# A change to a kernel

A Trainium2 kernel in raw Bass. Each change is traced through the code before it is run; then its result is given, and at the end why.

## The inputs

From the reference program:

~~~python
D_MODEL = 2048
BATCH = 1
SEQ = 256
DEPTH = 2
GRID_W = 64
CTX_LEN = 256
HEAD_DIM = 128
AXIS_DIM = HEAD_DIM // 2
N_Q_HEADS = 8
N_KV_HEADS = 2
ATTN_W = N_Q_HEADS * HEAD_DIM
KV_W = N_KV_HEADS * HEAD_DIM
CONV_W = D_MODEL - ATTN_W
SHORT_K = 3
KV_LO = ATTN_W
KV_HI = ATTN_W + 2 * KV_W
EVEN_IN_W = KV_HI + 3 * CONV_W
HYENA_W = D_MODEL
FILTER_BANDS = 16
FILTER_EMB = 1 + 2 * FILTER_BANDS
FILTER_HIDDEN = 64
FILTER_MOD_SHIFT = 0.05
D_FF = 4 * D_MODEL
ROPE_THETA = 10000.0
Q_BLOCK = 128
EPS = 1e-6
N_EVEN = (DEPTH + 1) // 2
N_ODD = DEPTH // 2
LAST_CTX_READ = ((DEPTH - 1) // 2) * 2
kernel_name = 'hybrid_gqa_shortconv_hyena_dit'
~~~

The reference program's inputs, by name, type and shape:

~~~text
x: float32 [1, 256, 2048]
c: float32 [1, 2048]
ctx: float32 [1, 256, 2048]
c_ctx: float32 [2048]
mod_w: float32 [2, 2048, 12288]
mod_b: float32 [2, 12288]
norm_mix_g: float32 [2, 2048]
norm_ffn_g: float32 [2, 2048]
ffn_w1: float32 [2, 2048, 8192]
ffn_w2: float32 [2, 8192, 2048]
ev_w_in: float32 [1, 2048, 4608]
ev_q_norm: float32 [1, 128]
ev_k_norm: float32 [1, 128]
ev_conv_w: float32 [1, 3, 1024]
ev_w_out: float32 [1, 2048, 2048]
od_w_in: float32 [1, 2048, 6144]
od_conv_w: float32 [1, 3, 6144]
od_conv_b: float32 [1, 6144]
od_f_w1: float32 [1, 33, 64]
od_f_b1: float32 [1, 64]
od_f_freq: float32 [1, 64]
od_f_w2: float32 [1, 64, 64]
od_f_b2: float32 [1, 64]
od_f_w3: float32 [1, 64, 4096]
od_f_decay: float32 [1, 4096]
od_skip: float32 [1, 2048]
od_w_out: float32 [1, 2048, 2048]
final_g: float32 [2048]
~~~

## The kernel

This version passes the check below. Parts that the changes do not touch are left out, as marked.

~~~python
import math
from contextlib import ExitStack
import concourse.bass as bass
import numpy as np
from concourse import mybir
ALU = mybir.AluOpType
ACT = mybir.ActivationFunctionType
AX = mybir.AxisListType
F32 = mybir.dt.float32
F32R = mybir.dt.float32r
ds = bass.ds
P = 128
D_MODEL = 2048
T = 256
NCH = D_MODEL // P
# ... lines 16 to 27 left out
EPS = 1e-6
# ... lines 29 to 34 left out
U_EVOUT = 9
U_F0 = 13
U_D = 45
U_ODOUT = 57
U_F1 = 61
# ... lines 40 to 43 left out
MU_MIX = 4
MU_F0 = 12
# ... lines 46 to 48 left out
MU_F1 = 36
EIGHT = [(0, i) for i in range(8)]
def share(n, units, mods):
    return [(c // 8, c % 8) for c in range(n * mods * 8 // units, (n + 1) * mods * 8 // units)]
VEC = {}
# ... lines 54 to 57 left out
    VEC[_name] = (NVEC, _n)
    NVEC += _n
TAB = {}
NTAB = 0
for _name, _n in (("ident", 128), ("ones", 128), ("pick", 2)):
# ... lines 63 to 69 stand in the diff
class Steps:
    def __init__(self, eng, sem):
        self.eng, self.sem, self.base, self.n = eng, sem, 0, 0
    def done(self, ins):
        ins.then_inc(self.sem, 1)
        self.n += 1
        return self.base + self.n
    def wait(self, mark):
        self.eng.wait_ge(self.sem, mark)
    def last(self):
# ... lines 80 to 90 left out
        s.base, s.n = (i - self.start) * self.per + self.base0 if self.start else i * self.per + self.base0, 0
# ... lines 92 to 97 left out
        s.base, s.n = self.base0 + self.count * self.per, 0
        return r
def kernel_body(nc, x_in, ctx_in, vec_in, tab_in, fwd_in, rope_in, inv_in, small_in, fw3_in, decay_in,
                    mod_first, mod_rest, ffn_w1, ffn_w2, ev_w_in, ev_w_out, od_w_in, od_w_out, out):
    stack = ExitStack()
    with stack:
        def sb(name, shape, dt=F32):
            return stack.enter_context(nc.sbuf_tensor(name, shape, dt))
        def sem(name):
            return stack.enter_context(nc.semaphore(name))
        with ExitStack() as early:
            early_a = early.enter_context(nc.sbuf_tensor("early_a", [P, NCH, 2 * T], F32))
            early_b = early.enter_context(nc.sbuf_tensor("early_b", [P, NCH, 2 * T], F32))
            decay = early.enter_context(nc.sbuf_tensor("decay", [P, 2, D_MODEL], F32))
            fw3 = early.enter_context(nc.sbuf_tensor("fw3", [P, 2, D_MODEL], F32))
        act_a = sb("act_a", [P, NCH, 2 * T], F32R)
# ... lines 114 to 124 left out
        mv = sb("mv", [P, 192])
        mc = sb("mc", [P, 2, 32])
        silu = sb("silu", [P, 3, 32])
        gm = sb("gm", [P, NCH])
        gmc = sb("gmc", [P, NCH])
        summed = sb("summed", [P, 4, T + 2])
        worked = sb("worked", [P, 4, T])
        sq_sum = sb("sq_sum", [P, T])
        rstd = sb("rstd", [P, T])
        scr = sb("scr", [P, SCR])
        acc4 = stack.enter_context(nc.psum_tensor("acc", [P, 4, 512], F32))
# ... lines 136 to 142 stand in the diff
            return vec[:, o + a:o + a + (m if n is None else n)]
        ident = tab[:, 0:128]
        ones = tab[:, 128:256]
        pick = tab[:, 256:258]
# ... lines 147 to 180 left out
        EARLY, WIDE = m_slots(True), m_slots(False)
# ... lines 182 to 187 left out
        stat = sb("stat", [P, 6, 24])
        hstat = sb("hstat", [P, 8])
        def center_of(slot):
            return summed[:, slot, 1:T + 1]
# ... lines 192 to 198 stand in the diff
                     (ctx_raw, sq_sum, gmc, lambda k: mc[:, 1, k:k + 1], act_b, k))]
        consts_in = sem("consts_in")
        x_landed = sem("x_landed")
        ctx_landed = sem("ctx_landed")
# ... lines 203 to 214 left out
        psum_full = sem("psum_full")
        psum_free = sem("psum_free")
# ... lines 217 to 233 left out
        sq_act = sem("sq_act")
        sq_steps = sem("sq_steps")
        ms_full = sem("ms_full")
        var_ready = sem("var_ready")
        root_ready = sem("root_ready")
        diag_ready = sem("diag_ready")
        bc_full = sem("bc_full")
        rstd_ready = sem("rstd_ready")
# ... lines 242 to 281 left out
        out_ready = sem("out_ready")
# ... lines 283 to 285 left out
        def _(sp):
# ... lines 287 to 365 left out
            def mlp_mods(q, u, w_row, w2_row, mu, count, before):
                for n in range(8):
                    w, row, col = (ffn_w1, w_row, q * 2048) if n < 4 else (ffn_w2, q * 2048 + w2_row, 0)
                    unit(u + n, w, row, col + n % 4 * 512, mods(mu, share(n, 8, count)),
                         mods(mu, share(n - 1, 8, count)) if n else before)
# ... lines 371 to 398 left out
        def _(pe):
            def gemm(u, rhs, ready=None, mid=None, first=False, opening=False, closing=False, banks=acc):
# ... lines 401 to 405 left out
                def bank(ft):
                    if not first:
                        pe.wait_ge(psum_free, u * 4 + (ft - 3))
                for kg in range(4):
                    pe.wait_ge(hi_done, u * 4 + (kg + 1))
                    if ready is not None and not opening:
                        s, base, per = ready
# ... lines 413 to 426 left out
                    if opening:
                        s, base, per = ready
# ... lines 429 to 453 left out
            def gemm_wide(u, rhs, ready, banks, opening=False):
# ... lines 455 to 458 left out
                s, base, per = ready or (None, 0, 0)
                for kg in range(4):
                    pe.wait_ge(hi_done, u * 4 + (kg + 1))
                    if opening:
                        for kc in range(4):
                            pe.wait_ge(s, base + 4 * kg + kc + 1)
# ... lines 465 to 468 left out
                    else:
                        if ready is not None:
                            pe.wait_ge(s, base + per * 4 * (kg + 1))
# ... lines 472 to 487 left out
            def gemm_tokens(u, tiles, ready=None, late_mid=None):
                for kg in range(4):
                    pe.wait_ge(hi_done, u * 4 + (kg + 1))
                    if ready is not None:
                        s, base, per = ready
                        pe.wait_ge(s, base + per * 4 * (kg + 1))
# ... lines 494 to 501 left out
                    for bank, src, t in tiles:
                        for kc in range(4):
                            k = 4 * kg + kc
                            mm = pe.matmul(bank, src[:, k, t:t + P], w_lo[:, kg % 2, kc * 512:kc * 512 + 512],
                                           start=False, stop=(k == 15))
                        if kg == 3:
                            mm.then_inc(psum_full, 4 // len(tiles))
                    if kg < 3:
# ... lines 510 to 527 stand in the diff
                .then_inc(z_full, 1)
            pe.wait_ge(silu_ready, 1)
            pe.wait_ge(consts_in, 32)
            for i in range(4):
                for kc in range(4):
                    k = 4 * i + kc
                    mm = pe.matmul(aux[i][:, kc * P:kc * P + P], silu[:, 0, k:k + 1].to_broadcast([P, P]), ident,
# ... lines 535 to 537 left out
            pe.matmul(acc[3][0:FHID, 0:T], fw2, mlp_t[:, 2, :], start=True, stop=True).then_inc(z_full, 1)
# ... lines 539 to 561 left out
            def mod_turn(u):
                pe.wait_ge(row_copied, u + 1)
                if u >= 2:
                    pe.wait_ge(mc_ready, u - 1)
                    pe.wait_ge(rstd_ready, min(u - 1, 2))
# ... lines 567 to 578 left out
            for u in range(1, START):
# ... lines 580 to 588 left out
                else:
# ... lines 590 to 597 left out
                        mod_rows(u, 3)
                    else:
                        mod_rows(u, 3)
                        spectrum(j, (2,))
                        mod_turn(u)
# ... lines 603 to 613 stand in the diff
                pe.wait_ge(k_ready, 1)
                pe.wait_ge(psum_free, 4 * U_KV + 4)
                for g in range(N_KV):
                    for b in range(4):
                        mm = pe.transpose(acc[g][:, b * P:b * P + P], k_tok[:, b, g * P:g * P + P], ident)
                    mm.then_inc(kt_full, 1)
            def turn_queries(m, banks):
# ... lines 621 to 655 left out
            for i in range(2 * N_Q):
# ... lines 657 to 660 left out
                if i == 4:
                    turn_queries(1, aux[2:4])
# ... lines 663 to 666 left out
            pe.wait_ge(b_made, N_Q)
            for n in range(6):
                gemm_wide(U_CONV + n, act_a, None, BANKS[n % 2])
            for m in range(3):
# ... lines 671 to 677 stand in the diff
                              banks=BANKS[n % 2], opening=opening and n == 0)
                if closing:
                    pe.wait_ge(psum_free, u * 4 + 24)
                    gemm(u + 7, act_b, first=True, closing=True, banks=aux)
            mlp(0, U_F0, 32, 16, opening=True)
# ... lines 683 to 689 stand in the diff
                    for r in range(4):
                        mm = pe.matmul(aux[ct // 2][:, ct % 2 * T:ct % 2 * T + T], yf[:, r, ct * P:ct * P + P],
                                       inv[:, r, :], start=(r == 0), stop=(r == 3))
                    mm.then_inc(y_full, 1)
# ... lines 694 to 700 left out
            def hyena(j, first=False):
                for n in range(3):
                    gemm(j * 3 + (U_D + n), act_a, (normed, 48, 1),
                         mid=(None if first else (lambda: inverse(j - 1)), None, lambda: turn(j))[n],
                         opening=first and n == 0)
                pe.wait_ge(ut_ready, j * 2 + 2)
                for r in range(4):
                    for tt in range(2):
                        mm = pe.matmul(aux[r][:, :], fwd[:, tt, r * P:r * P + P], uT[:, tt, :],
# ... lines 710 to 713 left out
            with pe.Fori(1, 4) as j:
                hyena(j)
            gemm(U_ODOUT, act_b, (b_made, 80, 1), mid=lambda: inverse(3))
            for m in range(1, 3):
# ... lines 718 to 729 stand in the diff
            TT, TS, STT = dve.tensor_tensor, dve.tensor_scalar, dve.scalar_tensor_tensor
            def lo(u, kg, first=False):
                dve.wait_ge(hi_done, u * 4 + (kg + 1))
                if not first:
                    if kg == 1:
                        dve.wait_ge(psum_full, u * 4)
                    else:
                        dve.wait_ge(ws_free, u * 3 + (0, 0, 1, 2)[kg])
                TT(w_lo[:, kg % 2, :], w_raw[:, kg, :], w_hi[:, kg % 2, :].bitcast(F32), ALU.subtract)\
                    .then_inc(lo_done, 1)
            def mod_tiles(tiles, slots):
                for mu, i in tiles:
                    dve.wait_ge(m_landed[i % 4], mu * 32 + 16 * (i // 4 + 1))
# ... lines 743 to 745 left out
                    if i == 7:
                        dve.wait_ge(m_steps, mu * 8 + 8)
                        TT(m_part[:, 8:12], m_part[:, 0:8:2], m_part[:, 1:8:2], ALU.add).then_inc(m_pair, 1)
                        dve.wait_ge(m_pair, mu + 1)
                        TT(mv[:, ds(mu * 4 + 32, 4)], m_part[:, 8:12],
                           vec[:, ds(mu * 4 + (VEC["mod_b"][0] + 32), 4)], ALU.add).then_inc(mv_ready, 1)
            def body(u, fetched, post=None, mod=None, tiles=EIGHT, mid=None, last=False, slots=WIDE, closing=False):
                tiles = [] if mod is None else [(mod + m, i) for m, i in tiles]
                part = [tiles[len(tiles) * i // 4:len(tiles) * (i + 1) // 4] for i in range(4)]
                mod_tiles(part[0], slots)
                lo(u, 2)
                if mid:
                    mid()
                mod_tiles(part[1], slots)
                lo(u, 3)
                mod_tiles(part[2], slots)
                if not last:
                    lo(u + 1, 0)
                mod_tiles(part[3], slots)
                fetched()
                if not last and not closing:
                    lo(u + 1, 1)
                if post:
                    post()
            def fetch(u, ft, dst):
                dve.wait_ge(psum_full, u * 4 + (ft + 1))
                dve.tensor_copy(dst, acc[ft][:, 0:T]).then_inc(psum_free, 1)
# ... lines 773 to 780 left out
            def sums(u):
                for ft in range(4):
                    fetch(u, ft, center(ft))
            def all_sums(u, banks, low):
                dve.wait_ge(low_copied, low)
                TT(summed[:, :, 1:T + 1], banks[:, :, 0:T], summed[:, :, 1:T + 1], ALU.add).then_inc(psum_free, 4)
            def hidden(u, m, b):
                dve.wait_ge(psum_free, u * 4 + 4)
                for h in range(0, 4, 2):
                    c = summed[:, h:h + 2, 1:T + 1]
                    STT(out=worked[:, h:h + 2, :], in0=c, scalar=0.0, in1=c, op0=ALU.max, op1=ALU.mult).then_inc(b_val, 2)
# ... lines 792 to 795 left out
            def clear_squares(n17):
                dve.wait_ge(sq_steps, n17) if not (isinstance(n17, int) and n17 == 0) else None
                dve.memset(sq_sum[:, :], 0.0).then_inc(sq_steps, 1)
            def add_squares(step, sq, slots, src=worked):
                for i, slot in enumerate(slots):
                    dve.wait_ge(sq_act, sq + (i + 1))
                    dve.wait_ge(sq_steps, step + i)
                    TT(sq_sum[:, :], sq_sum[:, :], src[:, slot, :], ALU.add).then_inc(sq_steps, 1)
            def residual(u, m, gate, gates=None):
                if gates is not None:
                    dve.wait_ge(mv_ready, gates)
                for ft in range(4):
                    dve.wait_ge(psum_full, u * 4 + (ft + 1))
                    xc = x[:, ds(m * 4 + ft, 1), :].rearrange("p o t -> p (o t)")
                    STT(out=xc, in0=acc[ft][:, 0:T], scalar=mv[:, ds(m * 4 + (gate + ft), 1)], in1=xc,
                        op0=ALU.mult, op1=ALU.add).then_inc(psum_free, 1)
            def wide_residual(u, m, gate, xu, step, gates=None):
                if gates is not None:
                    dve.wait_ge(mv_ready, gates)
                for ft in range(4):
                    dve.wait_ge(psum_free, u * 4 + (ft + 1))
                    xc = x[:, m * 4 + ft, :]
                    STT(out=xc, in0=center(ft), scalar=mv[:, m * 4 + gate + ft:m * 4 + gate + ft + 1], in1=xc,
                        op0=ALU.mult, op1=ALU.add).then_inc(x_done, 1)
# ... lines 820 to 855 stand in the diff
                        if i >= 4:
                            dve.wait_ge(normed, base + i - 3)
                        STT(out=center(i % 4), in0=src[:, k, :], scalar=g[:, k:k + 1], in1=r[:, :],
                            op0=ALU.mult, op1=ALU.mult).then_inc(xn_ready, 1)
                    if i >= 2:
                        _, _, _, shift, dst, k = items[i - 2]
                        dve.wait_ge(nrm_hi, base + i - 1)
                        STT(out=dst[:, k, T:2 * T], in0=center((i - 2) % 4), scalar=shift(k),
                            in1=dst[:, k, 0:T].bitcast(F32), op0=ALU.add, op1=ALU.subtract).then_inc(normed, 1)
                    if i == 9 and between:
                        between()
            def gain(dst, scale, g):
                own.wait(own.done(STT(out=dst[:, :], in0=scale, scalar=1.0, in1=g, op0=ALU.add, op1=ALU.mult)))
            for tt in range(2):
                dve.memset(acc[tt][:, :], 0.0).then_inc(row_clear, 1)
# ... lines 871 to 873 left out
            own.wait(own.done(TS(silu[:, 2, :], silu[:, 1, :], 1.0, None, ALU.add)))
            own.wait(own.done(dve.reciprocal(silu[:, 1, :], silu[:, 2, :])))
            TT(silu[:, 0, :], vec[:, 0:32], silu[:, 1, :], ALU.mult).then_inc(silu_ready, 1)
            dve.wait_ge(silu_ready, 1)
            for layer in range(2):
                dve.wait_ge(z_full, layer + 1)
                z, k1, k2 = mlp_t[:, 0, :], mlp_t[:, 1, :], mlp_t[:, 3, :]
                own.wait(own.done(TS(z, acc[2 + layer][0:FHID, 0:T], vec[0:FHID, V("f_b%d" % (layer + 1))],
                                     vec[0:FHID, V("f_freq")], ALU.add, ALU.mult)))
                own.wait(own.done(TS(k1, z, 1 / TWO_PI, ROUND, ALU.mult, ALU.add)))
                own.wait(own.done(TS(k2, k1, ROUND, None, ALU.subtract)))
                for part in TWO_PI_PARTS:
                    own.wait(own.done(STT(out=z, in0=k2, scalar=-part, in1=z, op0=ALU.mult, op1=ALU.add)))
                TS(k1, z, -PI_IN, PI_IN, ALU.max, ALU.min).then_inc(arg_ready, 1)
            def first_modulation(u):
                c = START_COLS[u] * 4
                dve.wait_ge(row_turned, u + 1)
                TT(mc[:, :, c:c + 4], acc[2 + u % 2][:, 0:8].rearrange("p (f s) -> p s f", s=2),
                   v_("mod_b", c, 4).unsqueeze(1).to_broadcast([P, 2, 4]), ALU.add).then_inc(mc_ready, 1)
            def first_gains(g):
# ... lines 894 to 897 left out
                own.wait(own.done(STT(out=gmc[:, c], in0=mc[:, 1, 16 + 4 * g:20 + 4 * g], scalar=1.0,
                                      in1=v_("mix_g", 4 * g, 4), op0=ALU.add, op1=ALU.mult)))
            def windowed(j, tt):
# ... lines 901 to 904 left out
                for i in range(2):
                    mark = own.done(STT(out=filt[:, i, :], in0=win[:, tt, i, :], scalar=0.05, in1=aux[2 * tt + i][:, :],
                                        op0=ALU.add, op1=ALU.mult))
                own.wait(mark)
                own.done(TT(f_sum[:, tt, :], filt[:, 0, :], filt[:, 1, :], ALU.add))
                TT(f_dif[:, tt, :], filt[:, 0, :], filt[:, 1, :], ALU.subtract).then_inc(filt_made, 1)
# ... lines 911 to 917 left out
            norm(0, acc[2][:, 16:18])
            dve.wait_ge(bc_full, 1)
            squares_in(1)
            windowed(1, 0)
            first_modulation(1)
# ... lines 923 to 941 stand in the diff
                dve.wait_ge(stored, 64)
            def head_tables():
                own.wait(own.done(dve.memset(stat[:, 5, 8:16], -0.5)))
                dve.wait_ge(rope_landed, 16)
                by_tile = lambda ap: ap.rearrange("p (t d) -> p t d", t=2)
                for i, (k_table, q_table) in enumerate(((cos_k, cos_q), (sin_k, sin_q))):
                    gk, gq = (g[:, i * P:i * P + P].unsqueeze(1).to_broadcast([P, 2, P]) for g in (g_k, g_q))
                    own.wait(own.done(TT(by_tile(k_table), by_tile(q_table), gk, ALU.mult)))
                    own.wait(own.done(TT(by_tile(q_table), by_tile(q_table), gq, ALU.mult)))
            def rotated(val, tmp, cos, sin, heads, squared):
                for half in range(2):
# ... lines 953 to 955 left out
                    mark = own.done(TT(o, i, t.to_broadcast([P, heads, 2, 32]), ALU.mult))
                dve.wait_ge(hsq_ready, squared)
                own.wait(mark)
                by_head = val.rearrange("p (h d) -> p h d", h=heads)
                own.wait(own.done(TT(by_head, by_head, cos.unsqueeze(1).to_broadcast([P, heads, P]), ALU.mult)))
                return TT(val, val, tmp, ALU.add)
            def head_var(n):
                dve.wait_ge(hsq_ready, 8 * n + 8)
                c = slice(8 * n, 8 * n + 8)
                TS(stat[:, 1, c], stat[:, 0, c], 1.0 / HEAD_DIM, EPS, ALU.mult, ALU.add).then_inc(hvar_ready, 1)
# ... lines 966 to 971 left out
            def keys_scaled():
                own.wait(own.last())
                dve.wait_ge(hroot_ready, 1)
                for b in range(4):
                    for g in range(N_KV):
                        c = slice(g * P, g * P + P)
                        r = stat[:, 2, 2 * b + g:2 * b + g + 1]
                        if b < 2:
                            ins = TS(k_tok[:, b, c], k_tok[:, b, c], r, None, ALU.mult)
                        else:
                            ins = STT(out=k_tok[:, b, c], in0=k_tok[:, b, c], scalar=r, in1=g_k[:, 0:P], op0=ALU.mult, op1=ALU.mult)
                ins.then_inc(k_ready, 1)
# ... lines 984 to 989 left out
            def query_scales(m):
# ... lines 991 to 993 left out
                own.wait(own.done(TS(stat[:, 4, c], stat[:, 2, c], -SCALE, None, ALU.mult)))
# ... lines 995 to 1038 left out
            def conv(dst, src_ft, weights, bias):
# ... lines 1040 to 1046 left out
                for k, a in ((0, 0), (2, 2)):
                    marks = own.last() - 3
                    for ft in range(4):
                        own.wait(marks + ft)
                        own.done(STT(out=dst(ft), in0=summed[:, ft, a:a + T], scalar=vec[:, ds(weights(k) + ft, 1)],
                                     in1=dst(ft), op0=ALU.mult, op1=ALU.add))
            def gate_c(j):
                dve.wait_ge(low_copied, j * 12 + 4)
                TT(c_blk[:, :, :], BANKS[j][:, :, 0:T], summed[:, :, 1:T + 1], ALU.add).then_inc(psum_free, 4)
            def conv_u(j):
                u = j * 3 + (U_CONV + 1)
                dve.wait_ge(psum_free, u * 4 + 4)
                for ft in range(4):
                    mark = own.done(TT(center(ft), center(ft), c_blk[:, ft, :], ALU.mult))
                own.wait(mark)
                conv(lambda ft: y_blk[:, ft, :], None, lambda k: j * 4 + (VEC["ev_conv"][0] + 8 * k), None)
            def gate_b(j):
                u = j * 3 + (U_CONV + 2)
                own.wait(own.last())
                dve.wait_ge(psum_free, u * 4 + 4)
                for ft in range(4):
                    TT(worked[:, ft, :], center(ft), y_blk[:, ft, :], ALU.mult).then_inc(b_val, 1)
                low(lambda ft: ds(j * 4 + (8 + ft), 1), j * 4 + 8)
            for j in range(2):
                u, t = j * 3 + U_CONV, [share(j * 3 + n, 10, 8) for n in range(3)]
                body(u, lambda: gate_c(j), None, MU_MIX, t[0])
                body(u + 1, lambda: all_sums(u + 1, BANKS[(j + 1) % 2], j * 12 + 8), lambda: conv_u(j), MU_MIX, t[1])
                body(u + 2, lambda: all_sums(u + 2, BANKS[j], j * 12 + 12), lambda: gate_b(j), MU_MIX, t[2])
            clear_squares(34)
            dve.wait_ge(mv_ready, 4)
            for m in range(3):
# ... lines 1078 to 1088 stand in the diff
                    if n == 4:
                        clear_squares(step)
# ... lines 1091 to 1097 stand in the diff
                             mu, tiles)
                    else:
                        body(v, lambda: all_sums(v, BANKS[n % 2], q * 32 + low0 + n * 4 + 4), lambda: hidden(v, n, q * 16 + f0 + n * 4), mu, tiles)
            def mlp(q, u, layer, f0, xu, step, final=False):
                low = q * 32 + 132 + LOW_F0
                for m in range(4):
                    body(u + m, lambda: all_sums(u + m, BANKS[m % 2], low + m * 4 + 4), lambda: hidden(u + m, m, q * 16 + f0 + m * 4))
                clear_squares(step)
                gate = 80 + 96 * layer
                for m in range(3 if final else 4):
# ... lines 1108 to 1119 stand in the diff
                conv(dst, None, lambda k: j * 4 + (VEC["od_conv"][0] + 48 * k + col), j * 4 + (VEC["od_conv_b"][0] + col))
            def load_sums(u):
                dve.wait_ge(psum_free, u * 4 + 4)
            def x1_in(j):
                load_sums(j * 3 + U_D)
                od_conv(lambda ft: u_blk[:, ft, :], 16, j)
            def v_in(j):
                load_sums(j * 3 + (U_D + 1))
                od_conv(lambda ft: worked[:, ft, :], 32, j)
                marks = own.last() - 3
                for ft in range(4):
                    own.wait(marks + ft)
                    TT(u_blk[:, ft, :], u_blk[:, ft, :], worked[:, ft, :], ALU.mult).then_inc(u_ready, 1)
# ... lines 1133 to 1135 left out
            def product(j):
                dve.wait_ge(u_full, j * 4 + 4)
                flat = worked[:, :, :].rearrange("p f t -> p (f t)")
                for hf in range(2):
# ... lines 1140 to 1148 left out
                    own.wait(a)
                    own.done(TT(yf[:, hf, :], yf[:, hf, :], t0, ALU.subtract))
                    own.wait(b)
                    TT(yf[:, 2 + hf, :], yf[:, 2 + hf, :], t1, ALU.add).then_inc(yf_ready, 1)
            def convolved(j):
                for ct in range(4):
                    dve.wait_ge(y_full, j * 4 + (ct // 2 * 2 + 2))
                    mark = own.done(STT(out=center(ct), in0=u_blk[:, ct, :], scalar=vec[:, ds(j * 4 + (VEC["skip"][0] + ct), 1)],
                                        in1=aux[ct // 2][:, ct % 2 * T:ct % 2 * T + T], op0=ALU.mult, op1=ALU.add))
                for ct in range(4):
                    own.wait(mark - 3 + ct)
                    TT(worked[:, ct, :], center(ct), x0_blk[:, ct, :], ALU.mult).then_inc(b_val, 1)
                low(lambda ft: ds(j * 4 + ft, 1), j * 4 + 80)
            def hyena(j, first=False):
                for n, post in enumerate((x1_in, v_in, x0_in)):
                    body(j * 3 + (U_D + n), lambda: sums(j * 3 + (U_D + n)), lambda: post(j),
                         j + MU_D, share(n, 3, 1), slots=NARROW,
                         mid=None if n or first else (lambda: convolved(j - 1)))
                product(j)
# ... lines 1168 to 1193 stand in the diff
            def f(out_, in_, func, **kw):
                return act.activation(out_, in_, func, **kw)
            def hi(u, kg, first=False):
                act.wait_ge(landed[kg], u * 16 + (16 * START + 16))
                if not first:
                    act.wait_ge(hi_used, u * 4 + (kg - 1))
                    act.wait_ge(lo_done, u * 4 + (kg - 1))
                f(w_hi[:, kg % 2, :], w_raw[:, kg, :], ACT.Copy).then_inc(hi_done, 1)
            def low_halves(u, banks):
                act.wait_ge(psum_full, u * 4 + 4)
                f(summed[:, :, 1:T + 1], banks[:, :, T:2 * T], ACT.Copy).then_inc(low_copied, 4)
            def body(u, evac=None, mid=None, late_mid=None, last=False, closing=False, banks=None, turned=None):
                hi(u, 2)
                if mid:
                    mid()
                hi(u, 3)
                if late_mid:
                    late_mid()
                if not last:
                    hi(u + 1, 0)
                    if banks is not None:
                        low_halves(u, banks)
                    if turned:
                        turned()
                    if not closing:
# ... lines 1219 to 1226 stand in the diff
                    f(act_b[:, dst(ft), 0:T], worked[:, ft, :], ACT.Copy).then_inc(b_hi, 1)
            def squares(u, m):
                for ft in range(4):
                    act.wait_ge(psum_free, u * 4 + (ft + 1))
                    f(worked[:, ft, :], x[:, ds(m * 4 + ft, 1), :].rearrange("p o t -> p (o t)"), ACT.Square)\
                        .then_inc(sq_act, 1)
            def wide_squares(m, done):
                for ft in range(4):
                    act.wait_ge(x_done, done + (ft + 1))
                    f(worked[:, ft, :], x[:, m * 4 + ft, :], ACT.Square).then_inc(sq_act, 1)
# ... lines 1237 to 1239 left out
            def hidden_high(m, val):
                for h in range(0, 4, 2):
                    act.wait_ge(b_val, val + (h + 2))
                    f(act_b[:, m * 4 + h:m * 4 + h + 2, 0:T], worked[:, h:h + 2, :], ACT.Copy).then_inc(b_hi, 2)
            def norm_root(n):
                act.wait_ge(var_ready, n + 1)
                f(stat[:, 1, 0:2], stat[:, 0, 0:2], ACT.Sqrt).then_inc(root_ready, 1)
# ... lines 1247 to 1255 stand in the diff
                    f(dst[:, k, 0:T], summed[:, i % 4, 1:T + 1], ACT.Identity, bias=shift(k)).then_inc(nrm_hi, 1)
            act.wait_ge(consts_in, 32)
            f(silu[:, 1, :], vec[:, 0:32], ACT.Exp, scale=-1.0).then_inc(expc, 1)
            act.wait_ge(arg_ready, 1)
            f(mlp_t[:, 2, :], mlp_t[:, 1, :], ACT.Sin).then_inc(sin_done, 1)
            for i in range(4):
                act.wait_ge(silu_full, i + 1)
                f(wide[:, i * 512:i * 512 + 512], aux[i][:, :], ACT.Copy).then_inc(silu_wide, 1)
# ... lines 1264 to 1267 left out
            def row_copy(u):
# ... lines 1269 to 1271 left out
                f(rows[:, u % 2, :], acc[u % 2][:, :], ACT.Copy).then_inc(row_copied, 1)
            def windows(j):
                own.wait(own.done(f(decay[:, :, j * 512:j * 512 + 512], decay[:, :, j * 512:j * 512 + 512], ACT.Abs)))
                for tt in range(2):
                    if j:
                        act.wait_ge(filt_made, j * 2 + (tt - 1))
                    for i in range(2):
                        ins = f(win[:, tt, i, :], decay[:, i, j * 512:j * 512 + 512], ACT.Exp,
                                scale=v_("minus_t", 2 * tt + i, 1))
                    ins.then_inc(win_ready, 1)
            def spectrum_out(j, parts=range(4)):
                for r in parts:
# ... lines 1284 to 1286 left out
                    f(kout[r], aux[r][:, :], ACT.Copy).then_inc(kout_ready, 1)
# ... lines 1288 to 1290 left out
            def squares_in(n):
                src = (x, ctx_raw)[n]
                act.wait_ge((x_landed, ctx_landed)[n], 16)
                for k in range(NCH):
                    if k >= 4 or n:
                        act.wait_ge(sq_steps, 17 * n + k - 2 if k >= 4 else 17)
                    f(sq_early[:, k % 4, :], src[:, k, :], ACT.Square).then_inc(sq_act, 1)
# ... lines 1298 to 1378 left out
            def head_high(h):
                act.wait_ge(o_full, h + 1)
                f(act_b[:, h, 0:T], acc[2 + h % 2][:, 0:T], ACT.Copy).then_inc(b_hi, 1)
# ... lines 1382 to 1397 left out
            for j in range(2):
# ... lines 1399 to 1401 left out
                body(u + 2, lambda: high(lambda ft: ds(j * 4 + (8 + ft), 1), j * 4), banks=BANKS[j])
            for m in range(3):
                body(m + U_EVOUT, lambda: wide_squares(m, m * 4), banks=BANKS[m % 2])
            body(U_EVOUT + 3, lambda: squares(U_EVOUT + 3, 3), closing=True)
            def mlp(q, u, v0, done, closing=False, last=False):
                for m in range(4):
                    body(u + m, lambda: hidden_high(m, q * 16 + v0 + m * 4), banks=BANKS[m % 2])
                for m in range(3 if closing else 4):
# ... lines 1410 to 1421 stand in the diff
            def turned(j):
                for tt in range(2):
                    act.wait_ge(ut_full, j * 2 + (tt + 1))
                    f(uT[:, tt, :], aux[tt][:, :], ACT.Copy).then_inc(ut_ready, 1)
            def hyena(j, first=False):
                for n in range(3):
                    body(j * 3 + (U_D + n), mid=None if n or first else (lambda: y_high(j - 1)),
# ... lines 1429 to 1433 left out
                    .then_inc(k_landed[1], 16)
            hyena(0, True)
            with act.Fori(1, 4) as j:
                hyena(j)
            body(U_ODOUT, lambda: squares(U_ODOUT, 0), mid=lambda: y_high(3))
# ... lines 1439 to 1452 stand in the diff
                pool.wait_ge(hvar_ready, n + 1)
                c = slice(8 * n, 8 * n + 8)
                pool.tensor_tensor(stat[:, 2, c], stat[:, 1, c], stat[:, 5, 8:16], ALU.pow).then_inc(hroot_ready, 1)
def constants():
# ... lines 1457 to 1476 left out
    for a, pos in enumerate((row, col)):
        an = (pos[None, :] * freq[:, None]).astype(f4)
        for half in range(2):
            lo = a * axis + half * q
# ... lines 1481 to 1506 left out
    for tt in range(2):
# ... lines 1508 to 1536 left out
~~~

## The check

Each version is built for the chip and then run in the instruction-level simulator with its race detector on. The run must end, and the outputs must be finite and agree with the reference within bounds. A version can fail by a data race, a semaphore race, a deadlock, NaN or inf, wrong values, a read of memory that it has not written, or a refusal by the build. The simulator fills memory that was never written with NaN and refuses most reads of bytes that still belong to an earlier tile. The race detector takes semaphore waits and drains, with what follows from them, as order. Queue order serves between TensorE's matmuls and transposes, except in the row-tile case below; on another engine it does not order a compute instruction's write after an earlier compute instruction's read, whatever the distance. It also counts as data races, when nothing orders them, two engines on one PSUM bank and 32-partition quadrant, reads included; two matmuls from different row tiles of one tiling mode into one bank and quadrant; and two Pool instructions in which different Q7 cores both read or both write the same 16 partitions, the cores being counted from each operand's start partition. A wait on an engine's compute instruction covers its earlier compute instructions. Most reads of SBUF or PSUM bytes last written under another tensor's name are refused, padding included.

## Change 1, to the kernel above

~~~diff
--- before.py
+++ after.py
@@ -63,7 +63,7 @@
     TAB[_name] = (NTAB, _n)
     NTAB += _n
 SCR = 7168
-NORM_STEPS = (17, 34, 51, 119, 136, 204)
+NORM_STEPS = (17, 34, 47, 111, 124, 188)
 TWO_PI_PARTS = (6.28125, 0.0019350051879882812, 3.0199159795074593e-07)
 ROUND = 1.5 * 2.0 ** 23
 PI_IN = 3.1415925
@@ -136,7 +136,7 @@
         aux4 = stack.enter_context(nc.psum_tensor("aux", [P, 4, 512], F32))
         acc, aux = ([four[:, i, :] for i in range(4)] for four in (acc4, aux4))
         BANKS = (acc4, aux4)
-        NORM_BANKS = {2: acc, 3: acc, 4: acc, 5: acc}
+        norm_sum, norm_row = aux4[:, 0:4:2, 0], aux[1][:, 0:T]
         k_dram = nc.dram_tensor("k_freq", [4, P, 4, 512], F32, kind="Internal").ap()
         def v_(name, a=0, n=None):
             o, m = VEC[name]
@@ -192,7 +192,7 @@
         def V(name):
             return slice(VEC[name][0], VEC[name][0] + 1)
         def x_items(shift):
-            return [(x, rstd, gm, lambda k: mv[:, shift + k:shift + k + 1], act_a, k) for k in range(NCH)]
+            return [(x, norm_row, gm, lambda k: mv[:, shift + k:shift + k + 1], act_a, k) for k in range(NCH)]
         def ctx_items(g):
             return [i for k in range(4 * g, 4 * g + 4) for i in
                     ((x, rstd, gm, lambda k: mc[:, 0, k:k + 1], act_a, k),
@@ -510,18 +510,25 @@
                         mm.then_inc(ws_free, 1)
                     if kg == 2 and late_mid:
                         late_mid()
-            def norm_sums(n, bank, a):
+            def norm_sums(n, sums, last=None):
+                def add(src, start, stop):
+                    for tt in range(2):
+                        mm = pe.matmul(sums[tt], src[:, tt * P:tt * P + P], ones[:, 0:1],
+                                       start=start, stop=stop)
+                    return mm
                 pe.wait_ge(sq_steps, NORM_STEPS[n])
-                for tt in range(2):
-                    mm = pe.matmul(bank[:, a + tt:a + tt + 1], sq_sum[:, tt * P:tt * P + P], ones[:, 0:1],
-                                   start=True, stop=True)
+                mm = add(sq_sum, True, last is None)
+                if last is not None:
+                    for ft in range(4):
+                        pe.wait_ge(sq_act, 4 * last + 33 + ft)
+                        mm = add(worked[:, ft, :], False, ft == 3)
                 mm.then_inc(ms_full, 1)
             def norm_spread(n, out_):
                 pe.wait_ge(diag_ready, n + 1)
                 pe.matmul(out_, ones, sq_sum[:, :], start=True, stop=True).then_inc(bc_full, 1)
-            def norm(n):
-                norm_sums(n, NORM_BANKS[n][0], 0)
-                norm_spread(n, NORM_BANKS[n][1][:, 0:T])
+            def norm(n, last):
+                norm_sums(n, [aux[0][:, 0:1], aux[2][:, 0:1]], last)
+                norm_spread(n, norm_row)
             pe.wait_ge(row_clear, 2)
             pe.wait_ge(small_landed, 16)
             pe.matmul(acc[2][0:FHID, 0:T], feats[:, T:T + FHID], feats[:, 0:T], start=True, stop=True)\
@@ -603,11 +610,11 @@
                         spectrum(j, (3,))
                 if u == 1:
                     pe.wait_ge(mc_ready, 1)
-                    norm_sums(0, acc[2], 16)
+                    norm_sums(0, [acc[2][:, 16:17], acc[2][:, 17:18]])
                     norm_spread(0, acc[2][:, T:2 * T])
                 if u == 2:
                     pe.wait_ge(mc_ready, 2)
-                    norm_sums(1, acc[3], 16)
+                    norm_sums(1, [acc[3][:, 16:17], acc[3][:, 17:18]])
             pe.wait_ge(mc_ready, START)
             pe.wait_ge(kout_ready, 16)
             def turn_keys():
@@ -671,7 +678,7 @@
                 gemm_wide(m + U_EVOUT, act_b, (b_made, 0, 1), BANKS[m % 2])
             pe.wait_ge(psum_free, 4 * (U_EVOUT + 2))
             gemm(U_EVOUT + 3, act_b, first=True, closing=True, banks=aux)
-            norm(2)
+            norm(2, 3)
             def mlp(q, u, n_in, v, opening=False, closing=False):
                 for n in range(7 if closing else 8):
                     gemm_wide(u + n, *((act_a, (normed, n_in, 1)) if n < 4 else (act_b, (b_made, v, 1))),
@@ -683,7 +690,7 @@
             for q in range(1, 3):
                 mlp(q, q * 8 + U_F0, 32, q * 16 + 16)
             mlp(3, 24 + U_F0, 32, 64, closing=True)
-            norm(3)
+            norm(3, 19)
             def inverse(j):
                 pe.wait_ge(yf_ready, j * 2 + 2)
                 for ct in range(4):
@@ -718,12 +725,12 @@
                 gemm_wide(m + U_ODOUT, act_b, None, BANKS[m % 2])
             pe.wait_ge(psum_free, 4 * (U_ODOUT + 2))
             gemm(U_ODOUT + 3, act_b, first=True, closing=True, banks=aux)
-            norm(4)
+            norm(4, 23)
             mlp(0, U_F1, 64, 96, opening=True)
             for q in range(1, 3):
                 mlp(q, q * 8 + U_F1, 64, q * 16 + 96)
             mlp(3, 24 + U_F1, 64, 144, closing=True)
-            norm(5)
+            norm(5, 39)
         @block.vector
         def _(dve):
             own = Steps(dve, dve_s)
@@ -820,36 +827,28 @@
                 x_squares(xu, step)
             def x_squares(xu, step):
                 add_squares(step, xu * 4 + 32, range(4))
-            def closing_residual(u, m, gate, xu, step, banks=acc):
-                def add(i):
-                    dve.wait_ge(sq_act, xu * 4 + (33 + i))
-                    dve.wait_ge(sq_steps, step + i)
-                    TT(sq_sum[:, :], sq_sum[:, :], worked[:, i, :], ALU.add).then_inc(sq_steps, 1)
+            def closing_residual(u, m, gate, banks=acc):
                 for ft in range(4):
                     dve.wait_ge(psum_full, u * 4 + (ft + 1))
                     xc = x[:, m * 4 + ft, :]
                     STT(out=xc, in0=banks[ft][:, 0:T], scalar=mv[:, m * 4 + gate + ft:m * 4 + gate + ft + 1], in1=xc,
                         op0=ALU.mult, op1=ALU.add).then_inc(psum_free, 1)
-                    if ft:
-                        add(ft - 1)
-                add(3)
-            def root(src, n):
-                dve.wait_ge(ms_full, n)
-                s = [stat[:, i, 0:2] for i in range(6)]
-                TS(s[0], src, 1.0 / D_MODEL, EPS, ALU.mult, ALU.add).then_inc(var_ready, 1)
-                dve.wait_ge(root_ready, n)
-                own.wait(own.done(dve.reciprocal(s[2], s[1])))
-                own.wait(own.done(TT(s[3], s[2], s[2], ALU.mult)))
-                own.wait(own.done(TT(s[4], s[3], s[0], ALU.mult)))
-                own.wait(own.done(TS(s[5], s[4], -0.5, 1.5, ALU.mult, ALU.add)))
-                own.wait(own.done(TT(s[3], s[2], s[5], ALU.mult)))
             def norm(n, sums=None):
-                root(NORM_BANKS[n][0][:, 0:2] if sums is None else sums, n + 1)
+                dve.wait_ge(ms_full, n + 1)
+                var, half, root, inverse, step, fix = (stat[:, i, 0:2] for i in (0, 4, 1, 2, 3, 5))
+                TS(var, norm_sum if sums is None else sums, 1.0 / D_MODEL, EPS, ALU.mult, ALU.add).then_inc(var_ready, 1)
+                dve.wait_ge(var_ready, n + 1)
+                own.wait(own.done(TS(half, var, -0.5, None, ALU.mult)))
+                dve.wait_ge(root_ready, n + 1)
+                own.wait(own.done(dve.reciprocal(inverse, root)))
+                own.wait(own.done(TT(step, half, inverse, ALU.mult)))
                 for tt in range(2):
-                    ins = TS(sq_sum[:, tt * P:tt * P + P], ident, stat[:, 3, tt:tt + 1], None, ALU.mult)
+                    mark = own.done(TS(fix[:, tt:tt + 1], step[:, tt:tt + 1], inverse[:, tt:tt + 1], 1.5, ALU.mult, ALU.add))
+                for tt in range(2):
+                    own.wait(mark - 1 + tt)
+                    ins = TS(sq_sum[:, tt * P:tt * P + P], ident, inverse[:, tt:tt + 1], fix[:, tt:tt + 1], ALU.mult, ALU.mult)
                 ins.then_inc(diag_ready, 1)
-            def modulate(base, items, n_rstd, between=None):
-                dve.wait_ge(rstd_ready, n_rstd)
+            def modulate(base, items, between=None):
                 for i in range(len(items) + 2):
                     if i < len(items):
                         src, r, g, _, dst, k = items[i]
@@ -923,19 +922,20 @@
             windowed(1, 1)
             first_gains(0)
             norm(1, acc[3][:, 16:18])
-            modulate(0, ctx_items(0), 2)
+            dve.wait_ge(rstd_ready, 2)
+            modulate(0, ctx_items(0))
             first_modulation(2)
             for j in range(2, 4):
                 windowed(j, 0)
                 first_modulation(2 * j - 1)
                 first_gains(j - 1)
                 windowed(j, 1)
-                modulate(8 * j - 8, ctx_items(j - 1), 2)
+                modulate(8 * j - 8, ctx_items(j - 1))
                 first_modulation(2 * j)
             first_modulation(START - 1)
             first_gains(3)
             lo(0, 0, True)
-            modulate(24, ctx_items(3), 2)
+            modulate(24, ctx_items(3))
             lo(0, 1, True)
             dve.wait_ge(normed, 32)
             for stored in k_stored:
@@ -1078,11 +1078,12 @@
                 v = m + U_EVOUT
                 body(v, lambda: all_sums(v, BANKS[m % 2], m * 4 + 28), lambda: wide_residual(v, m, 32, m, m * 4 + 35),
                      MU_MIX, share(m + 6, 10, 8))
-            body(U_EVOUT + 3, lambda: closing_residual(U_EVOUT + 3, 3, 32, 3, 47, aux), None, MU_MIX, share(9, 10, 8), closing=True)
+            body(U_EVOUT + 3, lambda: closing_residual(U_EVOUT + 3, 3, 32, aux), None, MU_MIX, share(9, 10, 8), closing=True)
             def next_input(n, base, layer, shift, g, u):
                 gain(gm, mv[:, shift + 16:shift + 32], v_(g, 16 * layer, 16))
                 norm(n)
-                modulate(base, x_items(shift), n + 1, lambda: lo(u, 1))
+                dve.wait_ge(bc_full, n + 1)
+                modulate(base, x_items(shift), lambda: lo(u, 1))
             def mlp_mods(q, u, layer, f0, mu, count, first_gate, xu, step, closing=False):
                 low0 = 132 * layer + LOW_F0
                 for n in range(8):
@@ -1091,7 +1092,7 @@
                     v, tiles = u + n, share(n, 8, count)
                     gate = 80 + 96 * layer
                     if n == 7 and closing:
-                        body(v, lambda: closing_residual(v, 3, gate, xu + 3, step + 13, aux), None, mu, tiles, closing=True)
+                        body(v, lambda: closing_residual(v, 3, gate, aux), None, mu, tiles, closing=True)
                     elif n >= 4:
                         body(v, lambda: all_sums(v, BANKS[n % 2], q * 32 + low0 + n * 4 + 4),
                              lambda: wide_residual(v, n - 4, gate, xu + (n - 4), step + (n * 4 - 15), first_gate + n - 3),
@@ -1108,12 +1109,12 @@
                     body(u + m + 4, lambda: all_sums(u + m + 4, BANKS[m % 2], low + m * 4 + 20),
                          lambda: wide_residual(u + m + 4, m, gate, xu + m, step + m * 4 + 1))
                 if final:
-                    body(u + 7, lambda: closing_residual(u + 7, 3, gate, xu + 3, step + 13, aux), last=True)
+                    body(u + 7, lambda: closing_residual(u + 7, 3, gate, aux), last=True)
             dve.wait_ge(mv_ready, 12)
             next_input(2, 32, 0, 48, "ffn_g", U_F0)
             with own.loop(3, 0) as q:
-                mlp_mods(q, q * 8 + U_F0, 0, 16, q * 5 + MU_F0, 5, MU_F0, q * 4 + 4, q * 17 + 51)
-            mlp_mods(3, 24 + U_F0, 0, 16, 15 + MU_F0, 5, MU_F0, 16, 102, closing=True)
+                mlp_mods(q, q * 8 + U_F0, 0, 16, q * 5 + MU_F0, 5, MU_F0, q * 4 + 4, q * 17 + 47)
+            mlp_mods(3, 24 + U_F0, 0, 16, 15 + MU_F0, 5, MU_F0, 16, 98, closing=True)
             dve.wait_ge(mv_ready, MU_D)
             next_input(3, 48, 1, 96, "mix_g", U_D)
             def od_conv(dst, col, j):
@@ -1168,26 +1169,26 @@
             hyena(0, True)
             with own.loop(3, 50, 1) as j:
                 hyena(j)
-            clear_squares(119)
+            clear_squares(111)
             gate = 96 + 32
-            body(U_ODOUT, lambda: residual(U_ODOUT, 0, gate), lambda: x_squares(20, 120), mid=lambda: convolved(3))
+            body(U_ODOUT, lambda: residual(U_ODOUT, 0, gate), lambda: x_squares(20, 112), mid=lambda: convolved(3))
             for m in range(1, 3):
                 v = m + U_ODOUT
                 body(v, lambda: all_sums(v, BANKS[m % 2], m * 4 + LOW_F0 + 124),
-                     lambda: wide_residual(v, m, gate, m + 20, m * 4 + 120))
-            body(U_ODOUT + 3, lambda: closing_residual(U_ODOUT + 3, 3, gate, 23, 132, aux), closing=True)
+                     lambda: wide_residual(v, m, gate, m + 20, m * 4 + 112))
+            body(U_ODOUT + 3, lambda: closing_residual(U_ODOUT + 3, 3, gate, aux), closing=True)
             dve.wait_ge(mv_ready, MU_F1)
             next_input(4, 64, 1, 144, "ffn_g", U_F1)
-            mlp_mods(0, U_F1, 1, 96, MU_F1, 4, MU_F1, 24, 136)
+            mlp_mods(0, U_F1, 1, 96, MU_F1, 4, MU_F1, 24, 124)
             with own.loop(2, 0, 1) as q:
-                mlp(q, q * 8 + U_F1, 1, 96, q * 4 + 24, q * 17 + 136)
-            mlp(3, 24 + U_F1, 1, 96, 36, 51 + 136, final=True)
+                mlp(q, q * 8 + U_F1, 1, 96, q * 4 + 24, q * 17 + 124)
+            mlp(3, 24 + U_F1, 1, 96, 36, 51 + 124, final=True)
             norm(5)
-            dve.wait_ge(rstd_ready, 6)
+            dve.wait_ge(bc_full, 6)
             for n in range(4):
                 dve.wait_ge(scaled_ready, 4 * n + 4)
                 four = scr[:, 1024 * n:1024 * n + 1024].rearrange("p (k t) -> p k t", k=4)
-                TT(four, four, rstd[:, :].unsqueeze(1).to_broadcast([P, 4, T]), ALU.mult).then_inc(out_ready, 4)
+                TT(four, four, norm_row.unsqueeze(1).to_broadcast([P, 4, T]), ALU.mult).then_inc(out_ready, 4)
         @block.scalar
         def _(act):
             own = Steps(act, act_s)
@@ -1219,8 +1220,6 @@
                         hi(u + 1, 1)
                 if evac:
                     evac()
-                if closing and not last:
-                    hi(u + 1, 1)
             def high(dst, val):
                 for ft in range(4):
                     act.wait_ge(b_val, val + (ft + 1))
@@ -1247,9 +1246,9 @@
             def norm_spread(n, dst, src):
                 act.wait_ge(bc_full, n + 1)
                 f(dst[:, :], src, ACT.Copy).then_inc(rstd_ready, 1)
-            def norm(n, dst):
+            def norm(n, u):
                 norm_root(n)
-                norm_spread(n, dst, NORM_BANKS[n][1][:, 0:T])
+                hi(u, 1)
             def modulate(base, items):
                 for i, (_, _, _, shift, dst, k) in enumerate(items):
                     act.wait_ge(xn_ready, base + i + 1)
@@ -1410,12 +1409,12 @@
                     body(u + m + 4, lambda: (wide_squares(m, done + m * 4), scaled(m) if last else None), banks=BANKS[m % 2])
                 if closing:
                     body(u + 7, lambda: squares(u + 7, 3), last=last, closing=True)
-            norm(2, rstd)
+            norm(2, U_F0)
             modulate(32, x_items(48))
             with act.Fori(0, 3) as q:
                 mlp(q, q * 8 + U_F0, 8, q * 16 + 12)
             mlp(3, 24 + U_F0, 8, 60, closing=True)
-            norm(3, rstd)
+            norm(3, U_D)
             modulate(48, x_items(96))
             def y_high(j):
                 high(lambda ft: ds(j * 4 + ft, 1), j * 4 + 72)
@@ -1439,14 +1438,13 @@
             for m in range(1, 3):
                 body(m + U_ODOUT, lambda: wide_squares(m, m * 4 + 68), banks=BANKS[m % 2])
             body(U_ODOUT + 3, lambda: squares(U_ODOUT + 3, 3), closing=True)
-            norm(4, rstd)
+            norm(4, U_F1)
             modulate(64, x_items(144))
             with act.Fori(0, 3) as q:
                 mlp(q, q * 8 + U_F1, 88, q * 16 + 80)
             mlp(3, 24 + U_F1, 88, 128, closing=True, last=True)
             norm_root(5)
             scaled(3)
-            norm_spread(5, rstd, NORM_BANKS[5][1][:, 0:T])
         @block.gpsimd
         def _(pool):
             for n in range(3):
~~~

### Trace

1. The hunks in order.
- NORM_STEPS: entries 2 to 5 become 47, 111, 124, 188.
- Names: NORM_BANKS goes. `norm_sum = aux4[:, 0:4:2, 0]` (column 0 of banks aux[0] and aux[2]) and `norm_row = aux[1][:, 0:T]` arrive. x_items uses norm_row in place of rstd.
- PE norm_sums: an fp32 sum over sq_sum plus four `worked` slots, gated by sq_steps then sq_act. The target for norms 2 to 5 is aux[0]/aux[2] column 0; the spread goes to aux[1].
- PE norm calls: `last` = 3, 19, 23, 39. Norms 0 and 1 keep acc[2]/acc[3] columns 16 and 17.
- DVE: closing_residual loses its four adds into sq_sum, root is folded into norm, and modulate loses its rstd_ready wait. Callers wait rstd_ready 2 or bc_full.
- DVE step constants are shifted, and the final product reads norm_row.
- ACT: hi(u+1, 1) leaves the closing body for norm. The rstd copy is dropped for norms 2 to 5.

2. sq_steps counts. clear_squares(34) gives 35. wide_residual for m = 0, 1, 2 starts at 35, 39, 43 and ends at 47, equal to NORM_STEPS[2]. The q loop starts at 47, 64, 81, each trip being 1 + 16 = 17, and ends at 98. The closing chunk adds 1 + 12, giving 111. ODOUT: clear 112, then 116, 120, 124. F1: 124 + 51 = 175, plus 13 = 188. Every constant matches.

3. sq_act counts. Norms 0 and 1 give 32. Output chunks 0 to 2 bring 44, and chunk 3 gives 45 to 48. PE waits 4*3 + 33 + ft = 45..48. For last = 19 it waits 109..112, which is 32 + 16 + 64 = 112 at the end. For 23 the end is 128, and for 39 it is 192. All match.

4. Arithmetic in DVE norm: half = -0.5 var, step = half/root, fix = step*inverse + 1.5, and the diagonal is ident*inverse*fix, the same Newton step as before. The own marks number five (half, reciprocal, step, two fixes), and the removed root also had five, so the loop bases do not move. Each read of half, inverse, step and fix has an own wait in front. head_tables writes stat[:, 5, 8:16], while norm uses columns 0:2. This agrees.

5. Accumulation bits. Do two open groups share a bank? The targets are aux[0] and aux[2], separate banks, so the second start does not clear the first group's bits. The Trainium skill's PSUM page puts the zero region at one 2 KiB bank times the written quadrants, so the sums stay apart. Norms 0 and 1 close each single-matmul group at once.

6. What does aux hold when norm_sums starts? The PE order is `gemm(U_EVOUT + 3, act_b, first=True, closing=True, banks=aux)` and then `norm(2, 3)`. The gemm leaves a result in aux[0..3], which DVE reads in closing_residual: `in0=banks[ft][:, 0:T]` with banks = aux. The norm's first matmuls write aux[0][:, 0:1] and aux[2][:, 0:1] with start=True. In the removed version the sums went to acc[0], a bank outside this gemm's output.

7. Which wait stands before that first write? Only `pe.wait_ge(sq_steps, NORM_STEPS[n])` = 47. By step 2, 47 is reached by the last TT in the post of body(U_EVOUT + 2) on DVE. DVE then runs body(U_EVOUT + 3): lo(u,2), lo(u,3), mod tiles, lo(u+1,0), more mod tiles, and only then fetched() = closing_residual. The PE gemm needs lo(u,3) for its last group, so 47 is always in before the gemm ends. Nothing in the wait refers to psum_free 4*(U_EVOUT+3)+1 or +3, which are the increments of the reads of aux[0] and aux[2].

8. Does the second set of waits repair it? For ft = 0, PE waits sq_act 45. ACT squares posts it after psum_free u*4+1, which is the read of aux[0]. That wait comes after the start=True pair has already been issued. Moreover, the ft = 0 trip also writes aux[2] through tt = 1, while 45 implies only the read of aux[0]; the read of aux[2] comes at psum_free u*4+3. So the aux[2] write is unordered with DVE's read at ft = 2 in this trip too, and again at ft = 1.

9. Could lines left out of gemm order it? Lines 429 to 453 are not printed. The printed waits concern banks before they are written (`bank(ft)`) and weights. A wait inside gemm for its own result to be read would have to exist in its left-out lines, and nothing printed shows one. Conversely, psum_full orders DVE's read after the gemm's matmuls but says nothing about later PE writes.

10. Effect on values. DVE reaches its read after at least lo(u+1, 0) and two mod_tiles slices, so column 0 (token 0) of aux[0] and aux[2] can already hold the square sum in place of the projection. The residual for token 0 would be wrong. The access conflict comes first: PE writing and DVE reading one bank and all four quadrants with no order.

11. Remaining places. Norms 3, 4 and 5 have the same shape with step counts 111, 124, 188, so the same conflict recurs. PE reads `worked` after sq_act, and DVE next writes it only after ms_full, which is ordered. sq_sum is overwritten by the diagonal after ms_full, and the next clear follows bc_full.

12. norm_row life. PE writes aux[1] after diag_ready, which follows DVE's closing_residual on its queue and ms_full, which rests on sq_act 48 and so on psum_free for all four banks. DVE reads it after bc_full. The next aux writer in the MLP is chunk n = 1, behind normed 48 from the opening chunk, after all sixteen reads. Each modulate STT has at most one PSUM tensor input (in1), which is legal.

13. ACT hi(u, 1) now follows norm_root. Its lo_done condition is met by lo(u, 0) in DVE's closing body, and DVE's lo(u, 1) runs inside modulate at i = 9, after ACT has passed hi. The root needs only var_ready, so no cycle appears.

14. Weighing. The counts, the Newton step, norm_row and the weight conversion all close. The early matmuls into aux[0] and aux[2] do not: their wait of 47 is satisfied before DVE reads the closing product there, and the later sq_act waits cover too few banks. The forecast is a data race on an aux bank between TensorE and VectorE at norm 2, with a corrupted token 0 behind it. The one reservation is the unprinted part of gemm.

Verdict before the run: it fails with a data race (chance of passing: 5 in 100).

### Result

The version failed with a data race.

~~~text
PsumBankConflict: PSUM bank conflict (core 0): DVE READ(aux) and the earlier PE WRITE(aux) both use PSUM bank 4, partitions 0-31, and nothing orders them: the earlier instruction is PE instruction #2097 and engine DVE is only synchronized with PE instructions through #2060.
Prior Instruction I-4207 :  PE Matmult wait:S[sq_steps]>=47 out=[dt.float32@aux_set:[[2048, 128], [1, 1]]] in=[dt.float32@tab_set+128:[[258, 128], [1, 1]], dt.float32@sq_sum_set:[[256, 128], [1, 128]]] start_tensor_calc=True stop_tensor_calc=False tile_size=(128, 128) tile_position=(0, 0) 
Current Instruction I-16904 : DVE TensorScalarPtr wait:S[psum_full]>=49 out=[dt.float32@x_set+3072:[[4096, 128], [1, 256]]] in=[dt.float32@aux_set:[[2048, 128], [1, 256]], dt.float32@mv_set+44:[[192, 128], [1, 1]], dt.float32@x_set+3072:[[4096, 128], [1, 256]]] op0=AluOpType.mult reverse0=False op1=AluOpType.add reverse1=False apply_transpose=False is_tensor_scalar_addr=False is_scalar_tensor_tensor=True is_tensor_tensor_scan=False negate_second_output=False  update:S[psum_free]++1
~~~

## Trying a fix

Steps 6 to 8 found it: PE instruction #2097, waiting only for `S[sq_steps]>=47`, writes aux column 0, in PSUM bank 4, while DVE's `closing_residual` read, waiting `S[psum_full]>=49`, knows PE only through #2060. Norms 3 to 5 share the slip; acc is already drained at every such count.

~~~diff
--- before.py
+++ after.py
@@ -137,5 +137,5 @@
         acc, aux = ([four[:, i, :] for i in range(4)] for four in (acc4, aux4))
         BANKS = (acc4, aux4)
-        norm_sum, norm_row = aux4[:, 0:4:2, 0], aux[1][:, 0:T]
+        norm_sum, norm_row = acc4[:, 0:4:2, 0], aux[1][:, 0:T]
         k_dram = nc.dram_tensor("k_freq", [4, P, 4, 512], F32, kind="Internal").ap()
         def v_(name, a=0, n=None):
@@ -528,5 +528,5 @@
                 pe.matmul(out_, ones, sq_sum[:, :], start=True, stop=True).then_inc(bc_full, 1)
             def norm(n, last):
-                norm_sums(n, [aux[0][:, 0:1], aux[2][:, 0:1]], last)
+                norm_sums(n, [acc[0][:, 0:1], acc[2][:, 0:1]], last)
                 norm_spread(n, norm_row)
             pe.wait_ge(row_clear, 2)
~~~

Each count in NORM_STEPS from 47 on follows `all_sums` of the preceding unit, which reads acc after ACT's low halves, so acc is free while aux holds the closing product. The next acc gemm waits for `normed`, after DVE has read both sums. `norm_row` stays in aux[1]. No count changes, and the two sums keep separate banks. The remaining risk is a second fault behind this one, in the later conversion `hi(u, 1)` or left-out lines. Chance of passing: 88 in 100.

The patched version passed the check.

The run confirms that with the sums in `acc[0]` and `acc[2]` no race remains in the check, and no second fault showed; the patched version was not run on a chip. The patch cures the fault: it adds no wait, keeps the early start of the sums beside `closing_residual`, and leaves `norm_row` in `aux[1]`. The shared `norm` mends norms 2 to 5 at once; the two edits were tested only together.

## Why change 1 failed

The rule, from the check and the Trainium skill's PSUM page, is that two engines on one bank and quadrant need an order. Before change 1 NORM_BANKS put the sums in acc, and their wait included `add(3)`, which followed all four closing reads.

A chip could be harmed, depending on timing: that page gives an error and wrong data for such overlap, and an early sum can replace token 0's product even without overlap.

The trace in hindsight. The forecast was right. Step 7 decided it, with step 8 on the later waits.

Step 13 is false in "Its lo_done condition is met by lo(u, 0)". `hi(u, 1)` waits for `lo_done` of at least u*4, which `lo(u - 1, 3)` meets; `lo(u, 0)` brings u*4 + 1. The finding of no cycle survives.

Step 9 left open the unprinted lines of gemm; the message settles that they do not order this pair. The patched version shares the step counts, `norm_row` and the moved `hi`, and it passed. The recurrences at norms 3 to 5 in step 11 were not seen to fail, since the run stopped at norm 2; the patched version has none.

To carry over. When an accumulation is started earlier under a lower semaphore count, check that the waits before its first matmul cover every pending access by another engine to the PSUM bank and quadrants which that matmul writes; waits placed before later matmuls of the group do not protect that first write.
